# A change to a kernel

A Trainium2 kernel in Tile for eight cores. Each change is traced through the code before it is run; then its result is given, and at the end why.

## The inputs

From the reference program:

~~~python
D_MODEL = 1024
BATCH = 1
SEQ = 512
DEPTH = 2
D_MIX = D_MODEL
SB_HEAD_DIM = 64
SB_HEADS = (D_MIX // 2) // SB_HEAD_DIM
SB_WIDTH = SB_HEADS * SB_HEAD_DIM
SB_BLOCK = 128
GLA_HEADS = 4
GLA_DV = (D_MIX // 2) // GLA_HEADS
GLA_DK = GLA_DV // 2
GLA_K_WIDTH = GLA_HEADS * GLA_DK
GLA_V_WIDTH = GLA_HEADS * GLA_DV
GLA_RANK = 16
GLA_GATE_NORM = 16.0
GLA_CHUNK = 64
D_IN_PROJ = 3 * SB_WIDTH + 2 * GLA_K_WIDTH + 2 * GLA_V_WIDTH + GLA_RANK
N_GROUPS = 4
EXPERTS_PER_GROUP = 8
TOP_K_IN_GROUP = 2
D_EXPERT = 256
N_MOD = 6
EPS = 1e-6
kernel_name = "hybrid_sb_gla_hmoe_adaln"
_drawn_inputs = setup_float32
def setup_float32(seed: int = 0) -> dict:
    key = jax.random.key(0)
    ks = jax.random.split(key, 20)
    f32 = jnp.float32
    nrm = lambda k, shape, s: jax.random.normal(k, shape, f32) * s
    L, D = DEPTH, D_MODEL
    return {
        "x": nrm(ks[0], (BATCH, SEQ, D), 1.0),
        "c": nrm(ks[1], (BATCH, D), 1.0),
        "w_ada": nrm(ks[2], (L, D, N_MOD * D), 0.5 * D ** -0.5),
        "b_ada": nrm(ks[3], (L, N_MOD * D), 0.02),
        "norm_mix": 1.0 + nrm(ks[4], (L, D), 0.02),
        "norm_ffn": 1.0 + nrm(ks[5], (L, D), 0.02),
        "w_in": nrm(ks[6], (L, D, D_IN_PROJ), D ** -0.5),
        "w_gk2": nrm(ks[7], (L, GLA_RANK, GLA_K_WIDTH), GLA_RANK ** -0.5),
        "b_gk": 2.0 + nrm(ks[8], (L, GLA_K_WIDTH), 0.1),
        "q_gain": 1.0 + nrm(ks[9], (L, SB_HEAD_DIM), 0.02),
        "k_gain": 1.0 + nrm(ks[10], (L, SB_HEAD_DIM), 0.02),
        "gla_gain": 1.0 + nrm(ks[11], (L, GLA_DV), 0.02),
        "w_out": nrm(ks[12], (L, D_MIX, D), D_MIX ** -0.5),
        "w_router_grp": nrm(ks[13], (L, D, N_GROUPS), D ** -0.5),
        "b_router_grp": nrm(ks[14], (L, N_GROUPS), 0.01),
        "w_router_exp": nrm(ks[15], (L, D, N_GROUPS * EXPERTS_PER_GROUP), D ** -0.5),
        "b_router_exp": nrm(ks[16], (L, N_GROUPS * EXPERTS_PER_GROUP), 0.01),
        "w_gate": nrm(ks[17], (L, N_GROUPS, EXPERTS_PER_GROUP, D, D_EXPERT), D ** -0.5),
        "w_up": nrm(ks[18], (L, N_GROUPS, EXPERTS_PER_GROUP, D, D_EXPERT), D ** -0.5),
        "w_down": nrm(ks[19], (L, N_GROUPS, EXPERTS_PER_GROUP, D_EXPERT, D), D_EXPERT ** -0.5),
    }
def setup_float32(seed=0):
    import zlib
    import numpy as np
    out = dict(_drawn_inputs(seed))
    spreads = {}
    factors = {'norm_mix': 4.057,
     'norm_ffn': 3.149,
     'b_gk': 3.142,
     'q_gain': 8.0,
     'k_gain': 7.466,
     'gla_gain': 7.547,
     'b_router_grp': 5.635,
     'b_router_exp': 4.292}
    for name, (base, spread) in spreads.items():
        noise = np.random.default_rng([zlib.crc32(name.encode()), seed]).standard_normal(out[name].shape)
        drawn = base * np.exp(spread * noise) if base else spread * noise
        out[name] = __import__('jax').numpy.asarray(drawn.astype(out[name].dtype))
    for name, factor in factors.items():
        out[name] = (out[name] * factor).astype(out[name].dtype)
    return out
def setup_inputs():
    return {k: jnp.asarray(v).astype(jnp.bfloat16) for k, v in setup_float32(0).items()}
~~~

## The kernel

This version passes the check below. Parts that the changes do not touch are left out, as marked.

~~~python
import numpy as np
from concourse import mybir, bass
from concourse.kernels.custom_comms.mesh import (
    tile_mesh_allgather_device,
    tile_mesh_alltoall_device,
)
F32 = mybir.dt.float32
F16 = mybir.dt.float16
BF = mybir.dt.bfloat16
I32 = mybir.dt.int32
ACT = mybir.ActivationFunctionType
OP = mybir.AluOpType
AX = mybir.AxisListType
GROUPS = [list(range(8))]
ALL = ("core_a", "core_b", "hbm")
EPS = 1e-6
BIG = 1024.0
CAP = 64
def input_shard_spec():
    return {
        "c": (None, ALL),
        "w_ada": (None, ALL, None),
        "w_out": (None, None, ALL),
        "w_gate": (None, ("core_a", "core_b"), "hbm", None, None),
        "w_up": (None, ("core_a", "core_b"), "hbm", None, None),
        "w_down": (None, ("core_a", "core_b"), "hbm", None, None),
    }
# ... lines 28 to 51 left out
def kernel(tc, ins, outs):
    nc = tc.nc
    ve, te, gp, sy = nc.vector, nc.tensor, nc.gpsimd, nc.sync
# ... lines 55 to 60 left out
    ):
        def ps(dt=F32):
            n = 512 if dt == F32 else 1024
            return pp.tile([128, n], dt, name="ps", tag="ps")
        def after(later, earlier, sync=True):
            cls = mybir.DependencyClass.Sync if sync else mybir.DependencyClass.NoSync
            tc.add_manual_dep(
                later.ins, earlier.ins.name, mybir.DependencyInfo(cls, mybir.DependencyReason.DATA), reason="gate"
            )
        sc = nc.scalar
        act_set = sc.preload_act_table_set
        def warm(n, dep=None):
            p = ps()
            for i in range(n):
                m = te.matmul(p[:], wz[:, 0:128], wz[:], start=True, stop=True)
                if i == 0 and dep is not None:
                    after(m, dep)
        class Exchange:
            def __init__(self, outs_):
                self.cm = tc.collective(replica_groups=GROUPS, shared_outs=outs_, sems=len(outs_))
                self.cc = self.cm.__enter__()
                self.n = 0
            def send(self, o, i, kw):
                cc, n = self.cc, self.n
                self.n += 1
                inc = cc.remote_dma_broadcast_einops(o, i, remote_sem=cc.sems[n], **kw)
                cc.wait_inc(cc.sems[n], inc, acquire=[o])
            def close(self):
                self.cm.__exit__(None, None, None)
        AG = dict(repeat="R p f -> S p R f")
        A2A = dict(rearrange="R p S f -> S p R f")
        pid = sy.partition_id()
        pv = ve.partition_id()
        act_set("natural_log_exp_and_others")
        wz = pool.tile([128, 512], F16, name="wz")
        ve.memset(wz[:], 0.0)
        cb = pool.tile([128, 1], BF, name="cb")
        sy.dma_start(out=cb[:], in_=ins["c"][0].rearrange("(p o) -> p o", o=1))
        wa = [pool.tile([128, 6144], BF, name=f"wa{l}", tag=f"tW{l}") for l in range(2)]
        sy.dma_start(out=wa[0][:, 0:2048], in_=ins["w_ada"][0][:, 0:2048])
        tab = pool.tile([128, tab_np.shape[1]], F16, name="tab")
        sy.dma_start(out=tab[:, 0:128], in_=table[:, 0:128])
        T = {k: tab[:, o : o + n] for k, (o, n) in off.items()}
        xb = pool.tile([128, 4, 1024], BF, name="xb", tag="tC")
# ... lines 105 to 107 left out
        vecs = pool.tile([128, 128], BF, name="vecs")
# ... lines 109 to 120 left out
        gqk = [pool.tile([128, 2, 64], BF, name=f"gqk{l}") for l in range(2)]
        small = [pool.tile([128, 68], BF, name=f"small{l}") for l in range(2)]
        wrf = [pool.tile([128, 8, 36], BF, name=f"wrf{l}") for l in range(2)]
        brr = [pool.tile([1, 36], BF, name=f"brr{l}") for l in range(2)]
        def load_win(l):
            wi[l] = pool.tile([128, 8, 528], BF, name=f"wi{l}", tag="wi")
            w = ins["w_in"][l].rearrange("(k p) f -> p k f", p=128)
            hh = pid // 2
            half = pid % 2
            cols = [
                (0, pid * 64, 64),
                (64, 512 + pid * 64, 64),
                (128, 1024 + pid * 64, 64),
                (192, 2560 + pid * 64, 64),
                (256, 1536 + hh * 64, 64),
                (320, 1792 + hh * 64, 64),
                (384, 2048 + hh * 128 + half * 64, 64),
                (448, 2048 + hh * 128 + (1 - half) * 64, 64),
                (512, 3072, 16),
            ]
            for k0 in (0, 4):
                for o, s, n in cols:
                    kk = slice(k0, k0 + 4)
                    src = w[:, kk, s : s + n] if isinstance(s, int) else w[:, kk, bass.ds(s, n)]
                    sy.dma_start(out=wi[l][:, kk, o : o + n], in_=src)
        def load_small(l):
            s = small[l]
            hh = pid // 2
            gp.memset(s[0:64, 0:64], 0.0)
            sy.dma_start(out=s[0:16, 0:64], in_=ins["w_gk2"][l][:, bass.ds(hh * 64, 64)])
            sy.dma_start(out=s[16:17, 0:64], in_=ins["b_gk"][l : l + 1, bass.ds(hh * 64, 64)])
            sy.dma_start(out=gqk[l][:, 0], in_=ins["q_gain"][l : l + 1, :].to_broadcast([128, 64]))
            sy.dma_start(out=gqk[l][:, 1], in_=ins["k_gain"][l : l + 1, :].to_broadcast([128, 64]))
            sy.dma_start(out=s[32:48, 0:64], in_=ins["w_gk2"][l][:, bass.ds(hh * 64, 64)])
            sy.dma_start(
                out=s[64:128, 66:67],
                in_=ins["gla_gain"][l].rearrange("(p o) -> p o", o=1)[bass.ds((pid % 2) * 64, 64), :],
            )
        def load_router(l):
            g = ins["w_router_grp"][l].rearrange("(k p) f -> p k f", p=128)
            e = ins["w_router_exp"][l].rearrange("(k p) f -> p k f", p=128)
            sy.dma_start(out=wrf[l][:, :, 0:4], in_=g)
            sy.dma_start(out=wrf[l][:, :, 4:36], in_=e)
            sy.dma_start(out=brr[l][:, 0:4], in_=ins["b_router_grp"][l : l + 1, :])
            sy.dma_start(out=brr[l][:, 4:36], in_=ins["b_router_exp"][l : l + 1, :])
        def load_wout(l):
            wo[l] = pool.tile([128, 8, 128], BF, name=f"wo{l}", tag="wo")
            for h in range(2):
                sy.dma_start(
                    out=wo[l][h * 64 : h * 64 + 64],
                    in_=ins["w_out"][l][h * 512 : h * 512 + 512, :].rearrange("(r p) c -> p r c", p=64),
                )
        def load_exp(l, gate=None):
            wgu[l] = pool.tile([128, 4, 8, 512], BF, name=f"wgu{l}", tag="wgu")
            wd[l] = pool.tile([128, 4, 2, 1024], BF, name=f"wd{l}", tag="wd")
# ... lines 176 to 189 left out
        idf = pool.tile([128, 128], F32, name="idf")
        gp.tensor_copy(idf[:], T["ident"])
        idb = pool.tile([128, 128], BF, name="idb")
        gp.tensor_copy(idb[:], T["ident"])
        tricf = pool.tile([128, 258], F32, name="tricf")
# ... lines 195 to 197 left out
        onesf = pool.tile([128, 128], F32, name="onesf")
        gp.memset(onesf[:], 1.0)
        ones16 = pool.tile([128, 128], F16, name="ones16")
        gp.memset(ones16[:], 1.0)
        def rsqrt(out, in_, n, tmp):
            ve.tensor_scalar(tmp, in_, 1.0 / n, EPS, op0=OP.mult, op1=OP.add)
            sc.activation(tmp, tmp, ACT.Ln)
            sc.activation(out, tmp, ACT.Exp, scale=-0.5)
        csg = pool.tile([128, 2], F32, name="csg")
        c2 = pool.tile([128, 2], F16, name="c2")
# ... lines 208 to 211 left out
        ve.tensor_copy(c2[:, 0:1], csg[:, 1:2])
        ve.tensor_tensor(c2[:, 1:2], csg[:, 1:2], c2[:, 0:1], op=OP.subtract)
        mods = pool.tile([128, 2, 48], F32, name="mods")
        vT = pool.tile([128, 128], F32, name="vT")
        vT2 = vT[:].rearrange("p (l j) -> p l j", l=2)
        def gemv(name, jobs, dsts):
            n = len(jobs)
            p = ps()
            for i, (l, j) in enumerate(jobs):
                te.matmul(
                    p[:, 2 * i : 2 * i + 2], wa[l][:, j * 128 : (j + 1) * 128], c2[:], start=True, stop=True
                )
            mp = pool.tile([128, n], F32, name=f"mp{name}")
            mg = pool.tile([128, 8, n], F32, name=f"mg{name}")
            def send():
                ve.tensor_reduce(
                    mp[:], p[:, 0 : 2 * n].rearrange("p (n t) -> p n t", t=2), axis=AX.X, op=OP.add
                )
                tile_mesh_allgather_device(tc, mg[:], mp[:], "R p f -> S p R f", replica_groups=GROUPS)
            def finish():
                ms = pool.tile([128, n], F32, name=f"ms{name}")
                got = ve.tensor_reduce(ms[:], mg[:].rearrange("p r f -> p f r"), axis=AX.X, op=OP.add)
                o = 0
                for l, j0, j1 in dsts:
                    w = j1 - j0
                    ve.tensor_tensor(mods[:, l, j0:j1], ms[:, o : o + w], vT2[:, l, j0:j1], op=OP.add)
                    o += w
                return got
            return send, finish
        sendA, finA = gemv("A", [(0, j) for j in range(16)], [(0, 0, 16)])
        sendA()
        pvv = ps(BF)
        te.transpose(pvv[:, 0:128], vecs[:], idb[:])
        ve.tensor_copy(vT[:], pvv[:, 0:128])
        xTb = pool.tile([128, 8, 512], BF, name="xTb", tag="wd")
        ss0 = pool.tile([128, 4], F32, name="ss0")
        rs0 = pool.tile([128, 4], F32, name="rs0")
        rt0 = pool.tile([128, 4], F32, name="rt0")
# ... lines 250 to 255 left out
        for ts in ((0, 1), (2, 3)):
            for t in ts:
                if t < 2:
                    sqj = wk.tile([128, 1024], BF, name="sqj", tag="f2k", bufs=2)
# ... lines 260 to 266 left out
        Gm = pool.tile([128, 2, 8], F32, name="Gm")
        Gf = pool.tile([128, 2, 8], F32, name="Gf")
        def fullgain(dst, l, sc_chunk, nrm):
            ve.scalar_tensor_tensor(
                dst[:, l],
                mods[:, l, sc_chunk * 8 : sc_chunk * 8 + 8],
                1.0,
                vT2[:, l, nrm : nrm + 8],
                op0=OP.add,
                op1=OP.mult,
            )
        fullgain(Gm, 0, 1, 48)
        after(sy.dma_start(out=wa[0][:, 2048:6144], in_=ins["w_ada"][0][:, 2048:6144]), gotA)
# ... lines 280 to 284 left out
        p1 = pool.tile([128, 4, 512], F32, name="p1")
        shw = pool.tile([128, 528], F32, name="shw")
        sr0s, srn = [], []
        def shift_rows(l):
            sh2 = wk.tile([128, 8, 2], F16, name="sh2")
            ve.tensor_copy(sh2[:, :, 0], mods[:, l, 0:8])
            ve.tensor_tensor(sh2[:, :, 1], mods[:, l, 0:8], sh2[:, :, 0], op=OP.subtract)
            pa, pl = ps(), ps()
            for k in range(8):
                te.matmul(pa[0:2, :], sh2[:, k], wi[l][:, k, 0:512], start=k == 0, stop=k == 7)
            for k in range(8):
                te.matmul(pl[0:2, 0:16], sh2[:, k], wi[l][:, k, 512:528], start=k == 0, stop=k == 7)
            return pa, pl
        def shift_copy(sr):
            s16 = wk.tile([2, 2, 528], F16, name="sr")
            cp = ve.tensor_copy if not srn else sc.copy
            cp(s16[:, 0, 0:512], sr[0][0:2, :])
            cp(s16[:, 0, 512:528], sr[1][0:2, 0:16])
            ve.tensor_tensor(s16[:, 1, 0:512], sr[0][0:2, :], s16[:, 0, 0:512], op=OP.subtract)
            ve.tensor_tensor(s16[:, 1, 512:528], sr[1][0:2, 0:16], s16[:, 0, 512:528], op=OP.subtract)
            sr0s.append(s16)
            srn.append(1)
        def shift_bcast():
            s16 = sr0s.pop()
            pb_, pc = ps(), ps()
            for i in range(2):
                te.matmul(pb_[:], ones16[0:2, :], s16[:, i, 0:512], start=i == 0, stop=i == 1)
            for i in range(2):
                te.matmul(pc[:, 0:16], ones16[0:2, :], s16[:, i, 512:528], start=i == 0, stop=i == 1)
            sc.copy(shw[:, 0:512], pb_[:])
            sc.copy(shw[:, 512:528], pc[:, 0:16])
        sk = pool.tile([128, 8], F32, name="sk")
        sqk = pool.tile([128, 64], F32, name="sqk")
        qk32 = pool.tile([128, 2, 4, 64], F32, name="qk32")
        gate = pool.tile([128, 2, 256], F32, name="gate")
        ggb = []
        ly = [0]
        for l in range(2):
            g_ = pool.tile([128, 64], F32, name=f"ggb{l}")
            ggb.append(g_)
        def gains(l, gate=None):
            g0 = gp.tensor_scalar(ggb[l][:], gqk[l][:, 0], 0.125, None, op0=OP.mult)
            if gate is not None:
                after(g0, gate)
            gp.tensor_tensor(ggb[l][:], ggb[l][:], gqk[l][:, 1], op=OP.mult)
        gains(0)
        lrf = pool.tile([128, 4, 16], F32, name="lrf")
        lr2 = pool.tile([128, 4, 64], F16, name="lr2")
        gp.memset(lr2[:], 0.0)
        gp.memset(lr2[:, :, 16:17], 1.0)
        def evac1(t, pb, plr, rs):
            ve.scalar_tensor_tensor(
                p1[:, t, 0:512], pb[t][:], rs[:, t : t + 1], shw[:, 0:512], op0=OP.mult, op1=OP.add
            )
            if t < 3:
                evac2(t)
            for h in range(2):
                sc.activation(
                    sqk[:],
                    p1[:, t, h * 64 : h * 64 + 64],
                    ACT.Square,
                    accum_out=sk[:, 2 * t + h : 2 * t + h + 1],
                )
        def evac2(t):
            ve.tensor_tensor(qk32[:, 1, t], p1[:, t, 64:128], ggb[ly[0]][:], op=OP.mult)
            ve.tensor_scalar(gate[:, 1, t * 64 : t * 64 + 64], p1[:, t, 192:256], -30.0, None, op0=OP.max)
        def evac_lr(plr, rs):
            for t in range(4):
                ve.scalar_tensor_tensor(
                    lrf[:, t],
                    plr[:, t * 16 : t * 16 + 16],
                    rs[:, t : t + 1],
                    shw[:, 512:528],
                    op0=OP.mult,
                    op1=OP.add,
                )
        def split_lr():
            ve.tensor_copy(lr2[:, :, 0:16], lrf[:])
            ve.tensor_tensor(lr2[:, :, 32:48], lrf[:], lr2[:, :, 0:16], op=OP.subtract)
        hhi = pool.tile([128, 8, 512], F16, name="hhi", tag="tA")
        hlo = pool.tile([128, 8, 512], F16, name="hlo", tag="tB")
# ... lines 366 to 370 left out
        xT = pool.tile([128, 512], F32, name="xT")
        ve.tensor_copy(xT[:].unsqueeze(1), xTb[:, bass.ds(pv, 1), :])
        for t in (2, 3):
            sqj = wk.tile([128, 1024], BF, name="sqj", tag="f2k", bufs=2)
# ... lines 375 to 378 left out
        def proj0(k, t):
            for i, h in enumerate((hhi, hlo)):
                lh = h[:, k, t * 128 : (t + 1) * 128]
                te.matmul(pb[t][:], lh, wi[0][:, k, 0:512], start=k == 0 and i == 0, stop=k == 7 and i == 1)
                te.matmul(
                    plr[:, t * 16 : t * 16 + 16],
                    lh,
                    wi[0][:, k, 512:528],
                    start=k == 0 and t == 0 and i == 0,
                    stop=k == 7 and t == 3 and i == 1,
                )
# ... lines 390 to 402 left out
        warm(8)
        finB = [None]
        own = pool.tile([128, 2, 6], F32, name="own")
        ownG = pool.tile([128, 2, 2], F32, name="ownG")
        cst = pool.tile([128, 2, 36], F32, name="cst")
        wrof = pool.tile([128, 2, 36], BF, name="wrof")
        idb1 = pool.tile([128, 1], BF, name="idb1")
        gp.memset(idb1[:], 1.0)
        sf2 = pool.tile([128, 2, 8, 2], F16, name="sf2")
        def router_const(l):
            p = ps()
            for k in range(8):
                for i in range(2):
                    te.matmul(
                        p[:, 0:36],
                        sf2[:, l, k, i : i + 1].to_broadcast([128, 128]),
                        wrf[l][:, k],
                        start=k == 0 and i == 0,
                        stop=False,
                    )
            te.matmul(p[:, 0:36], ones16[0:1, :], brr[l][:], start=False, stop=True)
            sc.copy(cst[:, l], p[:, 0:36])
        def mods_send():
            send, finB[0] = gemv(
                "B",
                [(0, j) for j in range(16, 48)] + [(1, j) for j in range(48)],
                [(0, 16, 48), (1, 0, 48)],
            )
            return send
        def mods_finish():
            finB[0]()
            fullgain(Gm, 1, 1, 48)
            for l in range(2):
                fullgain(Gf, l, 4, 56)
            for l in range(2):
                ve.tensor_copy(
                    own[:, l, :].unsqueeze(2),
                    mods[:, l].rearrange("p (c d) -> p c d", c=6)[:, :, bass.ds(pv, 1)],
                )
                ve.tensor_copy(ownG[:, l, 0:1], Gm[:, l, bass.ds(pv, 1)])
                ve.tensor_copy(ownG[:, l, 1:2], Gf[:, l, bass.ds(pv, 1)])
            for l in range(2):
                ve.tensor_copy(wrof[:, l], wrf[l][:, bass.ds(pv, 1), :].rearrange("p a b -> p (a b)"))
                ve.tensor_copy(sf2[:, l, :, 0], mods[:, l, 24:32])
                ve.tensor_tensor(sf2[:, l, :, 1], mods[:, l, 24:32], sf2[:, l, :, 0], op=OP.subtract)
            load_win(1)
            load_small(1)
        def overflow(l, h, cnt, posm, cmb, rs, rT, ysend):
            with tc.If(cnt > CAP, preferred_fallthrough_block=False):
                pab = [ps(), ps()]
                pt_ = ps(F16)
                iot = wk.tile([128, CAP], F16, name="iot")
                ve.tensor_copy(iot[:], T["iota"])
                with tc.For_i(1, 512 // CAP, 1):
                    ve.tensor_scalar(iot[:], iot[:], float(CAP), None, op0=OP.add)
                    with tc.For_i(0, 4, 1) as e:
                        oh = wk.tile([128, 4, CAP], F16, name="ohx", tag="az", bufs=3)
                        ve.tensor_tensor(
                            oh[:],
                            iot[:].unsqueeze(1).to_broadcast([128, 4, CAP]),
                            posm[:]
                            .rearrange("p (t e) -> p t e", t=4)[:, :, bass.ds(e, 1)]
                            .to_broadcast([128, 4, CAP]),
                            op=OP.is_equal,
                        )
                        pw = wk.tile([128, 4, CAP], F16, name="pwx", tag="az", bufs=3)
                        ve.tensor_tensor(
                            pw[:], oh[:], cmb[:, :, bass.ds(e, 1)].to_broadcast([128, 4, CAP]), op=OP.mult
                        )
                        ve.tensor_tensor(
                            oh[:], oh[:], rs[:].unsqueeze(2).to_broadcast([128, 4, CAP]), op=OP.mult
                        )
                        xs = wk.tile([64, 1024], F16, name="xs", tag="qdT")
# ... lines 476 to 491 left out
                        xg = wk.tile([128, 8, CAP], F16, name="xgx", tag="az", bufs=3)
# ... lines 493 to 507 left out
                        si = wk.tile([64, 256], F32, name="six", tag="si", bufs=2)
                        sc.activation(si[:], p[0:64, 0:256], ACT.Silu)
                        act = wk.tile([64, 256], F16, name="actx", tag="act", bufs=2)
# ... lines 511 to 516 left out
                        aT = wk.tile([128, 2, 64], F16, name="aTx", tag="aT", bufs=2)
                        ve.tensor_copy(aT[:].rearrange("p f s -> p (f s)"), p[:, 0:128])
                        yc = wk.tile([64, 1024], F16, name="ycx", tag="kiT")
                        for n in range(2):
                            p = pab[n]
                            for f in range(2):
                                te.matmul(
                                    p[0:64, :],
                                    aT[:, f],
                                    wd[l][:, bass.ds(e, 1), f, n * 512 : (n + 1) * 512].rearrange(
                                        "p a n -> p (a n)"
                                    ),
# ... lines 529 to 535 left out
                        pst = wk.tile([64, 512], F16, name="pstx", tag="at16")
                        sc.copy(pst[:], p[0:64, 0:512])
                        for k in range(8):
# ... lines 539 to 545 left out
                            )
                            ve.tensor_tensor(ysend[:, h, k], ysend[:, h, k], p[:, 0:256], op=OP.add)
        for l in range(2):
            DT = F32 if l == 0 else F16
            idn = idf[:] if l == 0 else T["ident"]
            if l == 1:
                ly[0] = 1
                rs1 = pool.tile([128, 4], F32, name="rs1")
                ss = pool.tile([128, 4], F32, name="ss1")
# ... lines 555 to 577 left out
            if l == 0:
                ngains = []
                for i in range(2):
                    ng_ = pool.tile([128, 1], F32, name=f"ngain{i}")
                    ngains.append(ng_)
            ob_ = pool.tile([128, 4, 128], DT, name=f"obp{l}", tag="obp")
# ... lines 584 to 590 left out
            rk = wk.tile([128, 8], F32, name="rk")
# ... lines 592 to 597 left out
            lrT = wk.tile([64, 512], F16, name="lrT")
            sc.copy(lrT[:], pl[0:64, 0:512])
            U = gate
# ... lines 601 to 603 left out
            if l == 0:
                K2 = wk.tile([128, 4, 128], F16, name="K2")
                Q2 = wk.tile([128, 4, 192], F16, name="Q2")
# ... lines 607 to 613 left out
            else:
                qkn = wk.tile([128, 4, 128], F16, name="qkn")
# ... lines 616 to 638 left out
            if l == 0:
# ... lines 640 to 645 left out
                kT = wk.tile([128, 512], F16, name="kT")
                qT = wk.tile([128, 1024], F16, name="qT")
# ... lines 648 to 658 left out
            lg = wk.tile([128, 256], DT, name=f"lg{l}", tag="lg")
# ... lines 660 to 667 left out
            def score(i):
                n, parts = banks[i]
                z = ps()
                for kb, o in parts:
                    zr = z[:, o : o + 512 - kb * 128]
                    kc = slice(kb * 128, (kb + 1) * 128)
                    if l == 0:
                        te.matmul(zr, kT[:, kc], qT[:, kb * 128 : 512], start=True, stop=False)
                        te.matmul(zr, kT[0:64, kc], qT[0:64, 512 + kb * 128 : 1024], start=False, stop=True)
                    else:
                        te.matmul(zr, kT[0:64, kc], qT[0:64, kb * 128 : 512], start=True, stop=True)
                zs.append(z)
            azs = []
            def clamp(i):
                n = banks[i][0]
                az = wk.tile([128, 512], F32, name="az", tag="az", bufs=3)
                ve.tensor_scalar(az[:, 0:n], zs[i][:, 0:n], 30.0, None, op0=OP.min)
                azs.append(az)
            def softplus(i):
                n = banks[i][0]
                sc.activation(azs[i][:, 0:n], azs[i][:, 0:n], ACT.Exp)
                sc.activation(azs[i][:, 0:n], azs[i][:, 0:n], ACT.Ln, bias=1.0)
            sps = {}
            spt = {}
            def spmax_a(i):
                n = banks[i][0]
                sp = pool.tile([128, 512], F16, name=f"sp{i}_{l}", tag=f"sp{i}")
                ve.scalar_tensor_tensor(sp[:, 0:n], zs[i][:, 0:n], 1.0, azs[i][:, 0:n], op0=OP.mult, op1=OP.max)
                spt[i] = sp
            def spmax_b(i):
                sp = spt[i]
                parts = banks[i][1]
                dg = sp[:].rearrange("p (a b) -> p a b", a=2)[:, 0 : len(parts), 0:128]
                ve.tensor_tensor(
                    dg, dg, T["mdiag"].unsqueeze(1).to_broadcast([128, len(parts), 128]), op=OP.mult
                )
                for kb, o in parts:
                    sps[kb] = sp[:, o : o + 512 - kb * 128]
            ws = {}
            def suffix(i, mid=None):
# ... lines 708 to 719 left out
                w = pool.tile([128, 512], F16, name=f"w{i}_{l}", tag=f"w{i}")
# ... lines 721 to 739 left out
            dec = wk.tile([64, 8], F32, name="dec")
            e13 = wk.tile([128, 512], F32, name="e13", tag="f2k", bufs=2)
            e2 = wk.tile([128, 256], F32, name="e2")
# ... lines 743 to 747 left out
            qd = wk.tile([128, 256], F32, name="qd")
            ki = wk.tile([128, 256], F32, name="ki")
            kw = wk.tile([128, 256], DT, name=f"kw{l}", tag="kw")
# ... lines 751 to 756 left out
            if l == 0:
                gvt = lambda t: p1[:, t, 384:512]
                v32 = p1[:, :, 128:192]
                vhl = wk.tile([128, 2, 4, 64], F16, name="vhl")
# ... lines 761 to 763 left out
            else:
                gv = wk.tile([128, 4, 128], F16, name="gv")
                gp.tensor_copy(gv[:], p1[:, :, 384:512])
                v16 = wk.tile([128, 4, 64], F16, name="v16")
# ... lines 768 to 775 left out
            qdT = wk.tile([64, 512], F32, name="qdT")
            kiT = wk.tile([64, 512], F32, name="kiT")
# ... lines 778 to 782 left out
            else:
                qdm = wk.tile([64, 512], F16, name="qdm")
# ... lines 785 to 820 left out
            if l == 0:
                mp = mods_send()
            scT = wk.tile([128, 4, 128], DT, name=f"scT{l}", tag="scT")
            sts = [None]
            for n in range(1, 8):
                m = n - 1
                kvp = pkv[m % 2][0:64, (m // 2) * 128 : (m // 2 + 1) * 128]
                st = pool.tile([64, 128], DT, name=f"st{n}_{l}", tag=f"st{n}")
                if n == 1:
                    ve.tensor_copy(st[:], kvp)
                else:
                    ve.scalar_tensor_tensor(
                        st[:], sts[m][:], dec[:, m : m + 1], kvp, op0=OP.mult, op1=OP.add
                    )
                sts.append(st)
                if n == 1:
                    spmax_a(1)
# ... lines 838 to 850 left out
            du = pool.tile([128, len(vts), 4, 64], F16, name=f"du{l}", tag="du")
# ... lines 852 to 872 left out
            if l == 0:
                mp()
                ve.tensor_tensor(
                    du[:, 1].rearrange("p t d -> p (t d)"),
                    pdu[:, 0:256],
                    du[:, 0].rearrange("p t d -> p (t d)"),
                    op=OP.subtract,
                )
            stg = pool.tile([128, 2, 8, 74], F32, name="stg", tag="tW1")
            rT = pool.tile([128, 8, 512], F16, name="rT", tag="tC")
            rc = [
                pool.tile([128, 2, 8, 256], F16, name=f"rc{i}", tag="t" + "AB"[i])
                for i in range(2 if l == 0 else 1)
            ]
            xc = Exchange([r_[:, h] for h in range(2) for r_ in rc] + [stg[:, h] for h in range(2)] + [rT[:]])
            ob2 = wk.tile([128, 128], F32, name="ob2")
            so = wk.tile([128, 4], F32, name="so")
            ro = wk.tile([128, 4], F32, name="ro")
# ... lines 891 to 898 left out
            def obps(t):
                ve.scalar_tensor_tensor(
                    ob_[:, t, 64:128],
                    pobs[t // 2][:, (t % 2) * 128 : (t % 2) * 128 + 64],
                    ro[:, t : t + 1],
                    U[:, 1, t * 64 : t * 64 + 64],
                    op0=OP.mult,
                    op1=OP.mult,
                )
# ... lines 908 to 921 left out
            def po_add(n, kb):
                te.matmul(
                    po[0:64, kb * 128 : 512],
                    du[:, n, kb],
                    ws[kb],
                    start=False,
                    stop=kb == 0 and n == len(vts) - 1,
                )
# ... lines 930 to 938 left out
            chi = pool.tile([128, 512], F16, name="chi")
            sc.copy(chi[0:64, :], po[0:64, :])
            if l == 0:
                sc.activation(chi[64:128, :], pot[64:128, 0:512], ACT.Copy, scale=ngain[64:128, :])
            else:
                ve.tensor_scalar(chi[64:128, :], pot[64:128, 0:512], ngain[64:128, :], None, op0=OP.mult)
            srcs = [chi]
            if l == 0:
                clo = pool.tile([128, 512], F16, name="clo")
                ve.tensor_tensor(clo[0:64, :], po[0:64, :], chi[0:64, :], op=OP.subtract)
                ve.scalar_tensor_tensor(
                    clo[64:128, :],
# ... lines 951 to 953 left out
                    op0=OP.mult,
                    op1=OP.subtract,
                )
                srcs.append(clo)
            for h in range(2):
                for i in range(len(srcs)):
                    xc.send(rc[i][:, h], srcs[i][:, h * 256 : h * 256 + 256], AG)
            if l == 0:
                mods_finish()
            warm(16 if l == 0 else 10)
            alo = wk.tile([128, 512], F16, name="alo")
            x2 = wk.tile([128, 512], BF, name="x2b")
            a16 = wk.tile([128, 512], F16, name="a16")
            sts_ = wk.tile([128, 2, 74], F32, name="sts_")
            at16 = wk.tile([128, 512], F16, name="at16")
            pat = ps(F16)
            pys = [ps(), ps()]
            def outproj(h, i):
                for k in range(8):
                    te.matmul(
                        pys[h][:, 0:256],
                        wo[l][:, k],
                        rc[i][:, h, k],
                        start=i == 0 and k == 0,
                        stop=i == len(rc) - 1 and k == 7,
                    )
            def update(h):
                hs = slice(h * 256, h * 256 + 256)
                ve.scalar_tensor_tensor(
                    xT[:, hs], pys[h][:, 0:256], own[:, l, 2:3], xT[:, hs], op0=OP.mult, op1=OP.add
                )
                ve.tensor_scalar(a16[:, hs], xT[:, hs], ownG[:, l, 1:2], None, op0=OP.mult)
                sc.activation(x2[:, hs], xT[:, hs], ACT.Square)
                ve.scalar_tensor_tensor(
                    alo[:, hs], xT[:, hs], ownG[:, l, 1:2], a16[:, hs], op0=OP.mult, op1=OP.subtract
                )
            def stat(h):
                pst = ps()
                for j in range(2):
                    sl = slice((2 * h + j) * 128, (2 * h + j + 1) * 128)
                    te.matmul(pst[:, j * 37 + 36 : j * 37 + 37], x2[:, sl], idb1[:], start=True, stop=True)
                    te.matmul(pst[:, j * 37 : j * 37 + 36], a16[:, sl], wrof[:, l], start=True, stop=False)
                    te.matmul(pst[:, j * 37 : j * 37 + 36], alo[:, sl], wrof[:, l], start=False, stop=True)
                ve.tensor_copy(sts_[:, h], pst[:, 0:74])
                xc.send(stg[:, h], sts_[:, h], AG)
            for i in range(len(rc)):
                outproj(0, i)
            update(0)
            outproj(1, 0)
            stat(0)
            if len(rc) > 1:
                outproj(1, 1)
            update(1)
# ... lines 1007 to 1011 left out
            sc.copy(at16[:], pat[:, 0:512])
            xc.send(rT[:], at16[:], AG)
            xc.close()
            router_const(l)
            if l == 0:
                srp = shift_rows(1)
            lgt = wk.tile([128, 4, 37], F32, name="lgt")
            for h in range(2):
                red = ve.tensor_reduce(
                    lgt[:, 2 * h : 2 * h + 2].rearrange("p t f -> p (t f)"),
                    stg[:, h].rearrange("p r f -> p f r"),
                    axis=AX.X,
                    op=OP.add,
                )
            rs = wk.tile([128, 4], F32, name="rs")
            rst = wk.tile([128, 4], F32, name="rst")
            rsqrt(rs[:], lgt[:, :, 36], 1024.0, rst[:])
            warm(7, red)
            lo = wk.tile([128, 4, 36], F32, name="lo")
            ve.tensor_tensor(
                lo[:], lgt[:, :, 0:36], rs[:].unsqueeze(2).to_broadcast([128, 4, 36]), op=OP.mult
            )
            ve.tensor_tensor(lo[:], lo[:], cst[:, l].unsqueeze(1).to_broadcast([128, 4, 36]), op=OP.add)
            gm = wk.tile([128, 4], F32, name="gm")
            ve.tensor_reduce(gm[:], lo[:, :, 0:4], axis=AX.X, op=OP.max)
            pen = wk.tile([128, 4, 4], F32, name="pen")
            gmb = gm[:].unsqueeze(2).to_broadcast([128, 4, 4])
            ve.tensor_tensor(pen[:], lo[:, :, 0:4], gmb, op=OP.is_lt)
            em = wk.tile([128, 4, 32], F32, name="em")
# ... lines 1041 to 1048 left out
            emo = wk.tile([128, 4, 4], F32, name="emo")
            ve.tensor_copy(emo[:], em[:, :, bass.ds(pv * 4, 4)])
            m8 = wk.tile([128, 4, 8], F32, name="m8")
            for t in range(4):
                ve.max(m8[:, t], em[:, t])
            mk16 = wk.tile([128, 4, 4], F16, name="mk16")
# ... lines 1055 to 1070 left out
            posm = wk.tile([128, 16], F16, name="posm")
# ... lines 1072 to 1079 left out
            oh = wk.tile([128, 16, CAP], F16, name="oh", tag="az", bufs=3)
            ohs = [oh[:, 4 * t : 4 * t + 4] for t in range(4)]
            def oh_scale(t):
                ve.tensor_scalar(ohs[t], ohs[t], rs[:, t : t + 1], None, op0=OP.mult)
# ... lines 1084 to 1094 left out
            cmb = wk.tile([128, 4, 4], F32, name="cmb")
# ... lines 1096 to 1098 left out
            dm = wk.tile([128, 4], F32, name="dm")
            ve.tensor_tensor(dm[:], m8[:, :, 1], m8[:, :, 0], op=OP.subtract)
            gd = wk.tile([128, 4, 4], F32, name="gd")
            ve.tensor_tensor(gd[:], lo[:, :, 0:4], gmb, op=OP.subtract)
            ge = wk.tile([128, 4, 4], F32, name="ge")
# ... lines 1104 to 1106 left out
            gs = wk.tile([128, 4], F32, name="gs")
# ... lines 1108 to 1110 left out
            cw = wk.tile([128, 4], F32, name="cw")
# ... lines 1112 to 1114 left out
            cmr = wk.tile([128, 4, 4], F32, name="cmr")
# ... lines 1116 to 1118 left out
            xg = pool.tile([128, 8, 256], F16, name="xg", tag="tB")
# ... lines 1120 to 1138 left out
            cnf = wk.tile([128, 1], F32, name="cnf")
            ve.tensor_reduce(cnf[:], pcn[:, 0:4], axis=AX.X, op=OP.max)
            cni = wk.tile([128, 1], I32, name="cni")
            ve.tensor_copy(cni[:], cnf[:])
            PW = wk.tile([128, 16, CAP], F16, name="PW", tag="az", bufs=3)
# ... lines 1144 to 1152 left out
            def gate_up(pr, k0, k1, p):
                for k in range(k0, k1):
                    for h in range(2):
                        e = 2 * pr + h
                        te.matmul(
                            p[h * 64 : h * 64 + 64, :],
                            xg[:, k, e * 64 : (e + 1) * 64],
                            wgu[l][:, e, k],
                            start=k == 0,
                            stop=k == 7,
                        )
            def swiglu(p):
                si = wk.tile([128, 256], F32, name="si", bufs=2)
                sc.activation(si[:], p[:, 0:256], ACT.Silu)
                act = wk.tile([128, 256], F16, name="act", bufs=2)
                ve.tensor_tensor(act[:], si[:], p[:, 256:512], op=OP.mult)
                return act
            def act_t(act):
                pt = ps(F16)
                for f in range(2):
                    te.transpose(pt[:, f * 128 : (f + 1) * 128], act[:, f * 128 : (f + 1) * 128], T["ident"])
                aT = wk.tile([128, 2, 128], F16, name="aT", bufs=2)
                ve.tensor_copy(aT[:].rearrange("p f s -> p (f s)"), pt[:, 0:256])
                return aT
            def down(pr, aT):
                yc = wk.tile([128, 1024], F16, name="yc", bufs=2)
                for n in range(2):
                    p = ps()
                    for f in range(2):
                        for h in range(2):
                            te.matmul(
                                p[h * 64 : h * 64 + 64, :],
                                aT[:, f, h * 64 : (h + 1) * 64],
                                wd[l][:, 2 * pr + h, f, n * 512 : (n + 1) * 512],
                                start=f == 0,
                                stop=f == 1,
                            )
                    (sc.copy if n == 0 else ve.tensor_copy)(yc[:, n * 512 : (n + 1) * 512], p[:])
                ycs.append(yc)
# ... lines 1192 to 1200 left out
            PS = []
            for p2 in range(2):
# ... lines 1203 to 1209 left out
                s_ = pool.tile([128, 512], F16, name=f"PS{p2}")
                sc.copy(s_[:], p[:, 0:512])
                PS.append(s_)
            aT0 = act_t(act0)
            gate_up(1, 4, 8, pgb)
# ... lines 1215 to 1218 left out
            yrecv = pool.tile([128, 2, 8, 256], F16, name="yrecv", tag="tW1")
            ysend = pool.tile([128, 2, 8, 256], F16, name="ysend", tag="tW0")
            if l == 0:
                rA = pool.tile([128, 2, 8, 256], F16, name="rA", tag="tB")
                a16m = pool.tile([128, 512], F16, name="a16m")
                ssg = pool.tile([128, 8, 4], F32, name="ssg")
                ssp = pool.tile([128, 4], F32, name="ssp")
                x2 = wk.tile([128, 512], BF, name="x2b")
                outs_ = [rA[:, 0], rA[:, 1], ssg[:]]
            else:
                xo16 = pool.tile([128, 512], BF, name="xo16", tag="a16m")
                xf = pool.tile([128, 4, 128], BF, name="xf")
                ro_ = pool.tile([128, 4, 8, 128], BF, name="ro_", tag="tA")
                outs_ = [ro_[:, 2 * h : 2 * h + 2] for h in range(2)]
            xc = Exchange([yrecv[:, h] for h in range(2)] + outs_)
            def scatter(h, k2):
                p = ps()
                for k in (2 * k2, 2 * k2 + 1):
                    for pr in range(2):
                        te.matmul(
                            p[:, (k % 2) * 256 : (k % 2) * 256 + 256],
                            ycs[pr][:, k * 128 : (k + 1) * 128],
                            PS[pr][:, h * 256 : h * 256 + 256],
                            start=pr == 0,
                            stop=pr == 1,
                        )
                return p
            def scatter_copy(h, k2, p):
                (sc.copy if k2 % 2 else ve.tensor_copy)(
                    ysend[:, h, 2 * k2 : 2 * k2 + 2].rearrange("p k n -> p (k n)"), p[:]
                )
            def ysum(h):
                p = ps()
                for k in range(8):
                    te.matmul(p[:, 0:256], T["ident"], yrecv[:, h, k], start=k == 0, stop=k == 7)
                return p
            for k2 in range(4):
                scatter_copy(0, k2, scatter(0, k2))
            early = [scatter(1, 0), scatter(1, 1)]
            overflow(l, 0, cnt, posm, cmb, rs, rT, ysend)
            xc.send(yrecv[:, 0], ysend[:, 0], A2A)
            for k2 in range(4):
                scatter_copy(1, k2, early[k2] if k2 < 2 else scatter(1, k2))
            overflow(l, 1, cnt, posm, cmb, rs, rT, ysend)
            xc.send(yrecv[:, 1], ysend[:, 1], A2A)
            if l == 0:
                act_set("natural_log_exp_and_others")
            for h in range(2):
                hs = slice(h * 256, h * 256 + 256)
                p = ysum(h)
                ve.scalar_tensor_tensor(
                    (xT if l == 0 else xo16)[:, hs],
                    p[:, 0:256],
                    own[:, l, 5:6],
                    xT[:, hs],
                    op0=OP.mult,
                    op1=OP.add,
                )
                if l == 0:
                    if h == 0:
                        shift_bcast()
                    ve.tensor_scalar(a16m[:, hs], xT[:, hs], ownG[:, 1, 0:1], None, op0=OP.mult)
                    sc.activation(x2[:, hs], xT[:, hs], ACT.Square)
                    xc.send(rA[:, h], a16m[:, hs], AG)
                else:
                    pf = ps(BF)
                    for j in range(2):
                        t = 2 * h + j
                        te.transpose(pf[:, j * 128 : j * 128 + 128], xo16[:, t * 128 : (t + 1) * 128], idb[:])
                    last = sc.copy(xf[:, 2 * h : 2 * h + 2].rearrange("p t d -> p (t d)"), pf[:, 0:256])
                    xc.send(
                        ro_[:, 2 * h : 2 * h + 2],
                        xf[:, 2 * h : 2 * h + 2],
# ... lines 1292 to 1311 left out
~~~

## The check

Each version is built for the chip and then run in the instruction-level simulator with its race detector on. The run must end, and the outputs must be finite and agree with the reference within bounds. A version can fail by a data race, a semaphore race, a deadlock, NaN or inf, wrong values, a read of memory that it has not written, or a refusal by the build. The simulator fills memory that was never written with NaN and refuses most reads of bytes that still belong to an earlier tile. Tile gives a tile its slot at its first write; tiles of one tag take their slots in the order in which the code first writes them, while other ready work may be reordered; a deadlock over slots is found when the kernel is built.

## Change 1, to the kernel above

~~~diff
--- before.py
+++ after.py
@@ -214,7 +214,7 @@
         mods = pool.tile([128, 2, 48], F32, name="mods")
         vT = pool.tile([128, 128], F32, name="vT")
         vT2 = vT[:].rearrange("p (l j) -> p l j", l=2)
-        def gemv(name, jobs, dsts):
+        def gemv(name, jobs, dsts, mg=None):
             n = len(jobs)
             p = ps()
             for i, (l, j) in enumerate(jobs):
@@ -222,12 +222,16 @@
                     p[:, 2 * i : 2 * i + 2], wa[l][:, j * 128 : (j + 1) * 128], c2[:], start=True, stop=True
                 )
             mp = pool.tile([128, n], F32, name=f"mp{name}")
-            mg = pool.tile([128, 8, n], F32, name=f"mg{name}")
-            def send():
+            if mg is None:
+                mg = pool.tile([128, 8, n], F32, name=f"mg{name}")
+            def send(x=None):
                 ve.tensor_reduce(
                     mp[:], p[:, 0 : 2 * n].rearrange("p (n t) -> p n t", t=2), axis=AX.X, op=OP.add
                 )
-                tile_mesh_allgather_device(tc, mg[:], mp[:], "R p f -> S p R f", replica_groups=GROUPS)
+                if x is None:
+                    tile_mesh_allgather_device(tc, mg[:], mp[:], "R p f -> S p R f", replica_groups=GROUPS)
+                else:
+                    x.send(mg[:], mp[:], AG)
             def finish():
                 ms = pool.tile([128, n], F32, name=f"ms{name}")
                 got = ve.tensor_reduce(ms[:], mg[:].rearrange("p r f -> p f r"), axis=AX.X, op=OP.add)
@@ -400,8 +404,7 @@
         for t in range(4):
             evac1(t, pb, plr, rs0)
         evac_lr(plr, rs0)
-        warm(8)
-        finB = [None]
+        finB = {}
         own = pool.tile([128, 2, 6], F32, name="own")
         ownG = pool.tile([128, 2, 2], F32, name="ownG")
         cst = pool.tile([128, 2, 36], F32, name="cst")
@@ -422,31 +425,26 @@
                     )
             te.matmul(p[:, 0:36], ones16[0:1, :], brr[l][:], start=False, stop=True)
             sc.copy(cst[:, l], p[:, 0:36])
-        def mods_send():
-            send, finB[0] = gemv(
-                "B",
-                [(0, j) for j in range(16, 48)] + [(1, j) for j in range(48)],
-                [(0, 16, 48), (1, 0, 48)],
-            )
+        def mods_send(l, mg=None):
+            if l == 0:
+                send, finB[0] = gemv("B", [(0, j) for j in range(16, 48)], [(0, 16, 48)])
+            else:
+                send, finB[1] = gemv("C", [(1, j) for j in range(48)], [(1, 0, 48)], mg)
             return send
-        def mods_finish():
-            finB[0]()
-            fullgain(Gm, 1, 1, 48)
-            for l in range(2):
-                fullgain(Gf, l, 4, 56)
-            for l in range(2):
-                ve.tensor_copy(
-                    own[:, l, :].unsqueeze(2),
-                    mods[:, l].rearrange("p (c d) -> p c d", c=6)[:, :, bass.ds(pv, 1)],
-                )
-                ve.tensor_copy(ownG[:, l, 0:1], Gm[:, l, bass.ds(pv, 1)])
-                ve.tensor_copy(ownG[:, l, 1:2], Gf[:, l, bass.ds(pv, 1)])
-            for l in range(2):
-                ve.tensor_copy(wrof[:, l], wrf[l][:, bass.ds(pv, 1), :].rearrange("p a b -> p (a b)"))
-                ve.tensor_copy(sf2[:, l, :, 0], mods[:, l, 24:32])
-                ve.tensor_tensor(sf2[:, l, :, 1], mods[:, l, 24:32], sf2[:, l, :, 0], op=OP.subtract)
-            load_win(1)
-            load_small(1)
+        def mods_finish(l):
+            finB[l]()
+            if l == 1:
+                fullgain(Gm, 1, 1, 48)
+            fullgain(Gf, l, 4, 56)
+            ve.tensor_copy(
+                own[:, l, :].unsqueeze(2),
+                mods[:, l].rearrange("p (c d) -> p c d", c=6)[:, :, bass.ds(pv, 1)],
+            )
+            ve.tensor_copy(ownG[:, l, 0:1], Gm[:, l, bass.ds(pv, 1)])
+            ve.tensor_copy(ownG[:, l, 1:2], Gf[:, l, bass.ds(pv, 1)])
+            ve.tensor_copy(wrof[:, l], wrf[l][:, bass.ds(pv, 1), :].rearrange("p a b -> p (a b)"))
+            ve.tensor_copy(sf2[:, l, :, 0], mods[:, l, 24:32])
+            ve.tensor_tensor(sf2[:, l, :, 1], mods[:, l, 24:32], sf2[:, l, :, 0], op=OP.subtract)
         def overflow(l, h, cnt, posm, cmb, rs, rT, ysend):
             with tc.If(cnt > CAP, preferred_fallthrough_block=False):
                 pab = [ps(), ps()]
@@ -545,6 +543,8 @@
                                 stop=True,
                             )
                             ve.tensor_tensor(ysend[:, h, k], ysend[:, h, k], p[:, 0:256], op=OP.add)
+        mods_send(0)()
+        warm(5)
         for l in range(2):
             DT = F32 if l == 0 else F16
             idn = idf[:] if l == 0 else T["ident"]
@@ -818,8 +818,6 @@
                     te.matmul(
                         pdu[:, t * 64 : (t + 1) * 64], a_, b_, start=n == 0, stop=n == len(ops_) - 1
                     )
-            if l == 0:
-                mp = mods_send()
             scT = wk.tile([128, 4, 128], DT, name=f"scT{l}", tag="scT")
             sts = [None]
             for n in range(1, 8):
@@ -871,20 +869,23 @@
                     stop=n in (2, 3, 6, 7),
                 )
             if l == 0:
-                mp()
                 ve.tensor_tensor(
                     du[:, 1].rearrange("p t d -> p (t d)"),
                     pdu[:, 0:256],
                     du[:, 0].rearrange("p t d -> p (t d)"),
                     op=OP.subtract,
                 )
-            stg = pool.tile([128, 2, 8, 74], F32, name="stg", tag="tW1")
+            stg = pool.tile([128, 2, 8, 74], F32, name="stg", tag="tW0")
             rT = pool.tile([128, 8, 512], F16, name="rT", tag="tC")
             rc = [
                 pool.tile([128, 2, 8, 256], F16, name=f"rc{i}", tag="t" + "AB"[i])
                 for i in range(2 if l == 0 else 1)
             ]
-            xc = Exchange([r_[:, h] for h in range(2) for r_ in rc] + [stg[:, h] for h in range(2)] + [rT[:]])
+            outs_ = [r_[:, h] for h in range(2) for r_ in rc] + [stg[:, h] for h in range(2)] + [rT[:]]
+            if l == 0:
+                mgC = pool.tile([128, 8, 48], F32, name="mgC")
+                outs_.append(mgC[:])
+            xc = Exchange(outs_)
             ob2 = wk.tile([128, 128], F32, name="ob2")
             so = wk.tile([128, 4], F32, name="so")
             ro = wk.tile([128, 4], F32, name="ro")
@@ -959,8 +960,12 @@
                 for i in range(len(srcs)):
                     xc.send(rc[i][:, h], srcs[i][:, h * 256 : h * 256 + 256], AG)
             if l == 0:
-                mods_finish()
-            warm(16 if l == 0 else 10)
+                sendC = mods_send(1, mgC)
+                mods_finish(0)
+                load_win(1)
+                load_small(1)
+                sendC(xc)
+            warm(8 if l == 0 else 10)
             alo = wk.tile([128, 512], F16, name="alo")
             x2 = wk.tile([128, 512], BF, name="x2b")
             a16 = wk.tile([128, 512], F16, name="a16")
@@ -1014,6 +1019,7 @@
             xc.close()
             router_const(l)
             if l == 0:
+                mods_finish(1)
                 srp = shift_rows(1)
             lgt = wk.tile([128, 4, 37], F32, name="lgt")
             for h in range(2):
@@ -1216,8 +1222,8 @@
             down(0, aT0)
             aT1 = act_t(act1)
             down(1, aT1)
-            yrecv = pool.tile([128, 2, 8, 256], F16, name="yrecv", tag="tW1")
-            ysend = pool.tile([128, 2, 8, 256], F16, name="ysend", tag="tW0")
+            yrecv = pool.tile([128, 2, 8, 256], F16, name="yrecv", tag="tW0")
+            ysend = pool.tile([128, 2, 8, 256], F16, name="ysend", tag="tW1")
             if l == 0:
                 rA = pool.tile([128, 2, 8, 256], F16, name="rA", tag="tB")
                 a16m = pool.tile([128, 512], F16, name="a16m")
@@ -1259,13 +1265,16 @@
             xc.send(yrecv[:, 0], ysend[:, 0], A2A)
             for k2 in range(4):
                 scatter_copy(1, k2, early[k2] if k2 < 2 else scatter(1, k2))
+            pys2 = [ysum(0)]
             overflow(l, 1, cnt, posm, cmb, rs, rT, ysend)
             xc.send(yrecv[:, 1], ysend[:, 1], A2A)
             if l == 0:
                 act_set("natural_log_exp_and_others")
             for h in range(2):
                 hs = slice(h * 256, h * 256 + 256)
-                p = ysum(h)
+                if h == 1:
+                    pys2.append(ysum(1))
+                p = pys2[h]
                 ve.scalar_tensor_tensor(
                     (xT if l == 0 else xo16)[:, hs],
                     p[:, 0:256],
~~~

### Trace

1. Hunks in order.
- `gemv` takes an optional `mg`, and `send` an optional exchange `x`.
- `warm(8)` goes and `finB` becomes a dict.
- `mods_send(l, mg)` splits 80 jobs into B (32) and C (48).
- `mods_finish(l)` does one layer and no longer calls `load_win(1)` and `load_small(1)`.
- `mods_send(0)()` and `warm(5)` come before the layer loop.
- The old `mods_send` and `mp()` inside layer 0 are removed.
- `stg` moves from tag `tW1` to `tW0`.
- Layer 0's first exchange gains `mgC` [128, 8, 48] F32 and one semaphore.
- After the `rc` sends come job C's matmuls, `mods_finish(0)`, the loads and `sendC(xc)`; `warm` becomes 8.
- `mods_finish(1)` runs after `xc.close()`, before `shift_rows(1)`.
- `yrecv` takes `tW0`, `ysend` takes `tW1`.
- `ysum(0)` moves ahead of the second `overflow`.

2. Job lists. B is `[(0, j) for j in range(16, 48)]` with `dsts` `[(0, 16, 48)]`. That is n = 32, PSUM columns 0 to 63, and `finish` takes w = 32, o = 0 into `mods[:, 0, 16:48]`. C has n = 48, columns 0 to 95, and fills `mods[:, 1, 0:48]`. The first matmul writes columns 0:2, a middle one of C (i = 24) 48:50, the last 94:96. Each has `start=True, stop=True`. The Trainium skill's PSUM page says such a start clears written-bits over the whole bank but not data, so earlier pairs survive. With job A's 0:16, all 96 columns of `mods` get written.

3. Does job B have its inputs at the new earlier place? It reads `wa[0]` columns 2048 to 6143. They come from `sy.dma_start(out=wa[0][:, 2048:6144], ...)`, written well above the call and gated on `gotA`. `c2` was also written earlier. PE therefore waits on a load that depends on job A only. No circular wait appears.

4. PSUM slots at that point: `pb[t]` is read by `evac1(t, ...)` and `plr` by `evac_lr`, both before the call. B's bank is read at once by `send`'s `tensor_reduce`, where previously the combined bank stayed live through the state chain. `warm(5)` takes one bank that has no reader. Pressure falls.

5. Does `wa[1]` survive until job C? Its slot is `tW1`. Formerly `stg` took `tW1` at layer 0's first exchange, before the place where C now sits. The new `stg` takes `tW0`, whose owner `wa[0]` is last read by B before the loop. The sequence on `tW0` is `wa[0]`, `stg` 0, `yrecv` 0, `stg` 1, `yrecv` 1. On `tW1` it is `wa[1]`, `ysend` 0, `ysend` 1. `ysend` is first written by `scatter_copy(0, 0, ...)`, after C's matmuls in code order. The load of `wa[1]` is on an omitted line, but the old code read that tile earlier than the new code does, so the load precedes this place as well. Sizes: `wa` 12288 bytes, `yrecv` and `ysend` 8192, `stg` 4736. The larger tile still sets each slot's size.

6. Can a peer write `stg` while this core still reads `wa[0]`, or `yrecv` over an unread `stg`? Both tiles are named in their `Exchange(...)` outputs, so the collective owns them as shared outputs after the slot's previous owner has been released. In layer 0, `stg` is read by the two `lgt` reductions and the next collective is opened long after them. `yrecv` 0 is read by `ysum(0)` and `ysum(1)` before layer 1's `stg`. Each owner has a finite last reader that precedes the next owner, so there is no slot cycle.

7. Semaphore indices of the first exchange in layer 0. `outs_` has 4 `rc` halves, 2 `stg` halves, `rT`, `mgC`: 8 outputs, `sems=len(outs_)` = 8. Send order is `rc` n = 0 to 3, `mgC` n = 4, `stg[:, 0]` n = 5, `stg[:, 1]` n = 6, `rT` n = 7. The list puts `mgC` last; does that mismatch matter? `send` uses `cc.sems[n]` both as `remote_sem` and in `wait_inc`, and passes `acquire=[o]` explicitly. Thus each transfer has its own semaphore and names its own buffer. Every core issues the same order, so index 4 means `mgC` everywhere. Layer 1 has 2 + 2 + 1 = 5 outputs and 5 sends, unchanged.

8. Shapes of the new send: `mp` [128, 48], `mg` [128, 8, 48], with `"R p f -> S p R f"`, the same pattern that B passes to the mesh allgather. `mgC` has its own name and no earlier owner. Bytes: `mgB` 8·32·4 = 1024 plus `mgC` 8·48·4 = 1536 equals the former 2560; the `mp` and `ms` parts also sum to the former 320 each. There is no growth.

9. Is the source ready at `sendC(xc)`? `mods_send(1, mgC)` issues 48 matmuls into one bank. `send` then reduces PSUM into `mpC` on VectorE, which may read PSUM, and sends from SBUF. `mods_finish(0)`, in between, allocates no PSUM and does not depend on C.

10. Does layer 0 read any layer-1 value too early? `update` reads `own[:, 0, 2:3]` and `ownG[:, 0, 1:2]`; `stat` reads `wrof[:, 0]`; `router_const(0)` reads `sf2[:, 0]`. All are written by `mods_finish(0)`. `Gm[:, 0]` is written by `fullgain(Gm, 0, 1, 48)`, and `Gf[:, 0]` uses `mods[:, 0, 32:40]` from B.

11. Layer-1 readers: `shift_rows(1)` reads `mods[:, 1, 0:8]`, and the call `mods_finish(1)` stands just above it. `ownG[:, 1, 0:1]`, used by layer 0's `a16m`, also comes from there, after `fullgain(Gm, 1, 1, 48)`. `wrof[:, 1]` and `sf2[:, 1]` are read only in layer 1. `finish` reads `mgC` after `wait_inc(..., acquire=[o])` was written. No unwritten byte turns up.

12. The moved loads: `load_win(1)` creates `wi[1]` before `shift_rows(1)`, and `wi[0]`'s projection readers precede it. `load_small(1)` still comes before layer 1. The order against `mods_finish(0)` carries no data.

13. Can `ysum(0)` before `overflow(l, 1, ...)` block the cores? PE waits for all `yrecv[:, 0]` arrivals. Each core sends that half at `xc.send(yrecv[:, 0], ysend[:, 0], A2A)`, which needs its half-0 scatter and the first `overflow`, and nothing from any peer's second half. No cross-core cycle forms, whichever cores take the `If`.

14. The bank held over that `If`: `ysum(0)` holds one and `overflow` takes `pab` (2) and `pt_` (1). The first `overflow` already has `early` (2) plus the same three. All four `early` and `scatter` banks are consumed before `ysum(0)`. Some `overflow` lines are left out, but those printed write `ysend[:, h, k]`, not `yrecv`. For h = 1, `ysum(1)` is appended after h = 0 was consumed, so `pys2[1]` exists and follows the second send.

15. Weighing. The riskiest access is C's read of `wa[1]` while an exchange is already open to peers' writes; `stg = pool.tile(..., tag="tW0")` closes it, with `ysend` on `tW1` coming later. Second is the extra semaphore, closed by `sems=len(outs_)` giving 8 for 8 sends. What stays open is the builder's internal treatment of output order in a collective, on which the Trainium skill does not say. The forecast is that the version passes.

Verdict before the run: it passes the check (chance of passing: 82 in 100).

### Result

The version passed the check.

## Why change 1 passed

A near version read memory that it had not written, or went out of bounds:

~~~text
concourse.bass_interp.WorkerFailure: Worker process crashed during simulation: 1 (exit code 1), 2 (exit code 1), 3 (exit code 1), 4 (exit code 1), 5 (exit code 1), 6 (exit code 1), 7 (exit code 1), 8 (exit code 1)
Worker 1 raised RuntimeError: Attempt to read data for sbuf tensor mods_186 (id: 29) accessed memory that's uninitialized
(The other workers' errors are in this exception's `raised`, and on stderr.)
~~~

From that version to this one (the hunks that bear on the fault; 5 others are left out):

~~~diff
--- before.py
+++ after.py
@@ -405,5 +405,5 @@
             evac1(t, pb, plr, rs0)
         evac_lr(plr, rs0)
-        finB = [None]
+        finB = {}
         own = pool.tile([128, 2, 6], F32, name="own")
         ownG = pool.tile([128, 2, 2], F32, name="ownG")
@@ -426,12 +426,12 @@
             te.matmul(p[:, 0:36], ones16[0:1, :], brr[l][:], start=False, stop=True)
             sc.copy(cst[:, l], p[:, 0:36])
-        def mods_send(l):
+        def mods_send(l, mg=None):
             if l == 0:
                 send, finB[0] = gemv("B", [(0, j) for j in range(16, 48)], [(0, 16, 48)])
             else:
-                send, finB[0] = gemv("C", [(1, j) for j in range(48)], [(1, 0, 48)])
+                send, finB[1] = gemv("C", [(1, j) for j in range(48)], [(1, 0, 48)], mg)
             return send
         def mods_finish(l):
-            finB[0]()
+            finB[l]()
             if l == 1:
                 fullgain(Gm, 1, 1, 48)
@@ -545,5 +545,4 @@
                             ve.tensor_tensor(ysend[:, h, k], ysend[:, h, k], p[:, 0:256], op=OP.add)
         mods_send(0)()
-        mods_finish0 = finB[0]
         warm(5)
         for l in range(2):
@@ -885,6 +884,6 @@
             outs_ = [r_[:, h] for h in range(2) for r_ in rc] + [stg[:, h] for h in range(2)] + [rT[:]]
             if l == 0:
-                mp = mods_send(1)
-                outs_.append(mp.out[:])
+                mgC = pool.tile([128, 8, 48], F32, name="mgC")
+                outs_.append(mgC[:])
             xc = Exchange(outs_)
             ob2 = wk.tile([128, 128], F32, name="ob2")
@@ -962,9 +961,9 @@
                     xc.send(rc[i][:, h], srcs[i][:, h * 256 : h * 256 + 256], AG)
             if l == 0:
-                finB[0] = mods_finish0
+                sendC = mods_send(1, mgC)
                 mods_finish(0)
                 load_win(1)
                 load_small(1)
-                mp(xc)
+                sendC(xc)
             warm(8 if l == 0 else 10)
             alo = wk.tile([128, 512], F16, name="alo")
~~~

The easiest break was the link between a job and its finisher. `mods_finish(1)` has to run job C's `finish`, because only that writes `mods[:, 1, 0:48]`. The lines that keep it are `send, finB[1] = gemv("C", ...)` and `finB[l]()`, with `finB = {}`.

The near version had one cell. `mods_send(1)` put C's finisher into `finB[0]`. Then `finB[0] = mods_finish0` put B's back for `mods_finish(0)`, and nothing restored C's. The unchanged later call `mods_finish(1)` therefore ran B's finisher again and rewrote `mods[:, 0, 16:48]`. Next, `fullgain(Gm, 1, 1, 48)` reads `mods[:, 1, 8:16]`, which nobody had written. The message names tensor `mods` as uninitialized. It does not name the reading instruction; that `fullgain` is the likely one. The deciding rule, that memory must be written before it is read, comes from the check's text and the message.

The tag swap guards another risk. C's matmuls now stand after `Exchange(outs_)`, so, if opening the collective is what gives its outputs their slots (no text shown settles this), `stg` on `tW1` would need the slot of `wa[1]` ahead, in code order, of that tile's last read, and the opening would have to wait for that read. The near version issued those matmuls before the exchange. How the build would treat that mix was not run.

On a chip. No chip run of this version is shown, and a pass in the simulator leaves that open.

The trace in hindsight. The forecast was right. Steps 2, 9 and 11 carry it: C fills 48 columns of layer 1, is sent, and is finished before `shift_rows(1)`. Step 5 closes the tag swap correctly; 12288, 8192 and 4736 bytes recount, as do the 8 sends of step 7 and the 1024 + 1536 = 2560 bytes of step 8. The gap is in step 11: it takes `mods_finish(1)` to mean job C without quoting `finB[l]()`, the very link that failed in the near version. Step 6 leans on a guess about when a collective takes a slot, and step 14 on a partly omitted `overflow`. The pass settles, for the simulator only, step 15's doubt about output order in the collective.

To carry over. When one deferred job is split into several whose finishers are stored for later calls, trace which closure each call finds after every reassignment, and check that each column it must write is written before its first reader.
